# A change to a kernel

A Trainium2 kernel in raw Bass. Each change is traced through the code before it is run; then its result is given, and at the end why.

## The inputs

From the reference program:

~~~python
D_MODEL = 1024
BATCH = 1
SEQ = 512
DEPTH = 1
D_INNER = 2 * D_MODEL
SSD_HEAD_DIM = 64
SSD_HEADS = D_INNER // SSD_HEAD_DIM
SSD_GROUPS = 4
SSD_HEADS_PER_GROUP = SSD_HEADS // SSD_GROUPS
SSD_STATE = 128
CONV_WIDTH = 4
CHUNK = 128
XBC_WIDTH = D_INNER + 2 * SSD_GROUPS * SSD_STATE
DT_MIN = 0.001
DT_MAX = 0.1
POOL_WINDOWS = (2, 4, 8, 16)
POOL_GROUPS = len(POOL_WINDOWS)
POOL_WIDTH = D_MODEL
POOL_GROUP_WIDTH = POOL_WIDTH // POOL_GROUPS
N_BRANCHES = 2
D_FF = 4 * D_MODEL
N_MOD = 6
NORM_EPS = 1e-5
IN_SPLITS = (D_INNER,
             D_INNER + XBC_WIDTH,
             D_INNER + XBC_WIDTH + SSD_HEADS,
             D_INNER + XBC_WIDTH + SSD_HEADS + POOL_WIDTH)
IN_COLS = IN_SPLITS[-1] + N_BRANCHES * D_MODEL
ML_H = 4
ML_HD = D_MODEL // 8
ML_W = ML_H * ML_HD
ML_CONV = 4
ML_CHUNK = 64
ATT_H = 8
ATT_KV = 2
ATT_HD = 64
ATT_W = ATT_H * ATT_HD
WINDOW = 128
ATT_BLOCK = WINDOW
ROPE_THETA = 10000.0
MIX_W = ML_W + ATT_W
D_FF_2 = 2816
FFN_CONV = 3
def setup_inputs(seed=0):
    out = dict(first_inputs(seed))
    for name, value in second_inputs(seed + 1).items():
        if name != "x":
            out[name + "_2"] = value
    return out
def setup_inputs(seed=0):
    import zlib
    import numpy as np
    out = dict(_drawn_inputs(seed))
    spreads = {}
    factors = {'b_ada': 2.996,
     'conv_b': 8.0,
     'd_skip': 3.982,
     'ssd_norm_w': 3.702,
     'pre_mix_g_2': 4.133,
     'ml_conv_b_2': 64.0,
     'ml_i_b_2': 200.0,
     'ml_norm_g_2': 7.549,
     'attn_sinks_2': 4.611,
     'attn_norm_g_2': 4.135,
     'post_mix_g_2': 3.939,
     'pre_ffn_g_2': 2.952,
     'ffn_conv_b_2': 7.444,
     'post_ffn_g_2': 3.82}
    for name, (base, spread) in spreads.items():
        noise = np.random.default_rng([zlib.crc32(name.encode()), seed]).standard_normal(out[name].shape)
        drawn = base * np.exp(spread * noise) if base else spread * noise
        out[name] = __import__('jax').numpy.asarray(drawn.astype(out[name].dtype))
    for name, factor in factors.items():
        out[name] = (out[name] * factor).astype(out[name].dtype)
    return out
~~~

## The kernel

This version passes the check below. Parts that the changes do not touch are left out, as marked.

~~~python
from contextlib import ExitStack
import numpy as np
import concourse.bass as bass
from concourse import mybir
F32 = mybir.dt.float32
F32R = mybir.dt.float32r
ALU = mybir.AluOpType
ACT = mybir.ActivationFunctionType
AX_X = mybir.AxisListType.X
P = 128
D_MODEL = 1024
SEQ = 512
KD = D_MODEL // P
# ... lines 14 to 126 left out
def constants():
# ... lines 128 to 134 left out
    put("ones", np.ones((P, P)))
# ... lines 136 to 166 left out
def plan_steps(units):
    before, mid, end = ({u.n: [] for u in units} for _ in range(3))
# ... lines 169 to 171 left out
    def find(name, g=0):
        return at[name][g]
    def slot(s):
        return (mid, end)[s % 2][s // 2]
    def square_sums(norm, units_of):
        for pair, n in enumerate(units_of[:-1]):
            mid[n + 1].append(("sumsq", (norm, pair)))
        return [("sumsq", (norm, KD // 2 - 1))]
# ... lines 180 to 188 stand in the diff
        end[find("BC", g)] += [("silu", g)]
        mid[find("Z0", g)] += [("b_turn", g)]
    for g in range(GROUPS):
        scan = 2 * find("Z0", g) + 1
        turns = 2 * (find("X0", g + 1) if g + 1 < GROUPS else at["U"][0])
        for i in range(TC):
# ... lines 195 to 197 left out
            slot(max(scan + i + 3, turns + i)).append(("ssd_turn", (g, i)))
    for n, t in enumerate(WINDOW_ORDER):
        slot(2 * at["U"][0] + 3 + n).append(("window", t))
    slot(2 * at["U"][0] + 3 + KD).append(("window_last", 0))
    for pair in range(3):
        (mid[at["OUT"][pair + 1]] if pair < 2 else end[at["OUT"][2]]).append(("sumsq", (1, pair)))
        (mid[at["DN"][10 + 2 * pair]] if pair < 2 else end[at["DN"][13]]).append(("sumsq", (2, pair)))
    mid[at["QA0"][0]] += [("rope_k", 0)]
    end[at["GA"][0]] += [("rope_q", 0), ("rope_q", 1), ("ml_gates", 0)]
    mid[at["QK"][0]] += [("ml_scan", 0)]
    end[at["QK"][0]] += [("rope_q", 2), ("rope_q", 3), ("ml_exp", 0)]
    mid[at["QK"][1]] += [("ml_columns", 0)]
# ... lines 210 to 227 left out
    mid[wo] += all_sums(3)[:-1]
    end[wo] += [all_sums(3)[-1]]
    mid[wo + 1] += [("sumsq", (4, 0))]
    end[wo + 1] += [("sum3", 0), ("norm", 3)]
    mid[wo + 2] += [("sumsq", (4, 1))]
    end[wo + 2] += [("sumsq", (4, 2))]
    for pair in range(3):
        (mid[at["FD"][10 + 2 * pair]] if pair < 2 else end[at["FD"][13]]).append(("sumsq", (6, pair)))
    last = []
    ada_due = (at["UP"][0], at["FU"][0])
    for p, n in enumerate(ada_slots(at)):
        mid[n].append(("ada_piece", p))
        if p + 2 < 80:
            end[n].append(("ada_load", p + 2))
        if p % 8 == 7:
            (end[n] if n + 1 in ada_due else mid[n + 1]).append(("ada_sum", p // 8 + 2))
    rank = ["dt_turn", "silu", "b_turn", "ssd_out", "ssd_scores", "xs_turn", "ssd_turn", "rope_q", "ml_columns", "att_turn", "att_out",
            "att_scores", "k_turn", "att_join", "ml_out", "ml_scores"]
    for steps in (*mid.values(), *end.values()):
# ... lines 247 to 251 left out
    order = [s for u in units for s in before[u.n] + mid[u.n] + end[u.n]] + last
    return before, mid, end, last, order
BANKS_OF = {"ada_sum": "B", "dt_turn": "A", "dt_sums": "A", "seg_rows": "A", "b_turn": "A", "ssd_scores": "ABC",
            "ssd_out": "DBC", "ssd_turn": "A", "rope_k": "A", "rope_q": "A", "ml_columns": "AD", "k_turn": "A",
            "att_scores": "BC", "att_turn": "BC", "att_out": "D", "ml_scores": "BC", "ml_out": "DBACAC",
            "att_join": "A", "cross": "CADB", "sum3": "D", "norm0": "CD"}
# ... lines 258 to 260 left out
def build(nc, stream, w_ada, w_ada2, x_in, params_in, consts_in, out):
    units = plan_units()
    before, mid, end, last, order = plan_steps(units)
    bank_use, used = {}, {b: 0 for b in "ABCD"}
    for stage in [("norm0", 0), ("ada_sum", 1), ("ada_sum", 0)] + order:
        bank_use[stage] = []
# ... lines 267 to 272 stand in the diff
            banks = "AB"[item % 2]
        else:
            banks = BANKS_OF.get(name, "")
        for b in banks:
            bank_use[stage].append((b, used[b]))
            used[b] += 1
    conv_units = [u for u in units if u.name in ("X0", "X1", "BC", "QK")]
    conv_at = {(u.n, t): 2 * i + t for i, u in enumerate(conv_units) for t in range(2)}
    unit_at = {}
    for u in units:
        unit_at.setdefault(u.name, []).append(u.n)
    with ExitStack() as ctx:
# ... lines 285 to 290 stand in the diff
        par = alloc(ctx, "par", [N_PARAM])
        con = alloc(ctx, "con", [N_CONST])
        mod = alloc(ctx, "mod", [12 * KD])
        mul = alloc(ctx, "mul", [8, KD])
        half = alloc(ctx, "half", [24 * CONV_W + 24 + 8 * CONV_W + 8 + MH])
        cs = alloc(ctx, "cs", [2, KD])
        cst = alloc(ctx, "cst", [2, KD])
        with ExitStack() as s_ada:
# ... lines 299 to 301 left out
        tmp = alloc(ctx, "tmp", [4, SEQ])
        small = alloc(ctx, "small", [64])
        rstd = alloc(ctx, "rstd", [SEQ])
        with ExitStack() as s0:
            ada_first = alloc(s0, "ada_first", [2 * KD, ADA_COLS])
        with ExitStack() as s1:
            xs_tok = alloc(s1, "xs_tok", [2, TC, GW])
            with ExitStack() as s2:
# ... lines 310 to 327 left out
            with ExitStack() as s3:
                p_hi, p_lo, v_hi, v_lo = (alloc(s3, n, [KD, SEQ], F32R) for n in ("p_hi", "p_lo", "v_hi", "v_lo"))
        with ExitStack() as s4:
            f_hi, f_lo = (alloc(s4, n, [FF_HALF, SEQ], F32R) for n in ("f_hi", "f_lo"))
        with ExitStack() as s5:
# ... lines 333 to 350 left out
        with ExitStack() as s6:
            g_hi, g_lo = (alloc(s6, n, [G2_HALF, SEQ], F32R) for n in ("g_hi", "g_lo"))
            gel = alloc(s6, "gel", [SEQ])
        with ExitStack() as s7:
# ... lines 355 to 358 left out
        def sem(name):
            return ctx.enter_context(nc.semaphore(name))
# ... lines 361 to 366 left out
        first_in = [sem(f"first_in{i}") for i in range(KD)]
        x_first = [sem(f"x_first{i}") for i in range(4)]
        (par_in, hi_done, lo_done, unit_done, dve_chain, act_chain, pool_chain, ada_used, conv_a,
         conv_d, conv_t, conv_s, turned, x_ready, ysum_ready, norm_sq, norm_add, norm_rt, norm_tmp,
         norm_hi, norm_lo, cs_t, dt_f, dt_x, dt_e, dt_s, dt_acs, dt_last, seg_e, mix, pre_x, y_ready,
         y_sq, y_rs, y_norm, yt_h, yt_t, yt_l, z_t, xs_ready, b_ready, st_ready, ssd_read, gate_t, gate_used,
         win_ready, pl_hi, pl_lo, pv_hi, pv_lo, mx_t, mx_hi, mx_lo, x_back, hid_t, hid_hi, hid_lo, gel_a,
         gel_d, gel_g, hid2_t, hid2_hi, hid2_lo, kv_ready, rot_ready, qa_ready, ka_ready, sm_max, sm_exp,
         pt_ready, at_rs, at_sq, at_out, mg_x, mg_e, mg_s, col_ready, dec_ready, v_ready, ml_u,
# ... lines 376 to 382 stand in the diff
                "cs_t dt_f dt_x dt_e dt_s dt_acs dt_last seg_e mix pre_x y_ready y_sq y_rs y_norm yt_h yt_t yt_l "
                "z_t xs_ready b_ready st_ready ssd_read gate_t gate_used win_ready pl_hi pl_lo pv_hi pv_lo mx_t mx_hi "
                "mx_lo x_back hid_t hid_hi hid_lo gel_a gel_d gel_g hid2_t hid2_hi hid2_lo kv_ready rot_ready "
                "qa_ready ka_ready sm_max sm_exp pt_ready at_rs at_sq at_out mg_x mg_e mg_s col_ready dec_ready "
# ... lines 387 to 393 stand in the diff
        att_t = [prob[:, 2 * c:2 * c + 2, :].rearrange("p a (t d) -> p (a t) d", d=P) for c in range(2)]
        att_t += [prob_t[:, 2 * c:2 * c + 2, :, :].rearrange("p a r d -> p (a r) d") for c in range(2)]
        seg_rhs = [seg_first[:, c, :, :] for c in range(TC - 1)] + [seg_last[:, :, :]]
        seg_rows = yt_hi[:, 0, :].rearrange("p (c t) -> p c t", c=TC)
# ... lines 398 to 404 left out
        ident, tri, ones = cc("ident"), cc("tri"), cc("ones")
# ... lines 406 to 418 left out
        def conv_par(u, t):
# ... lines 420 to 423 left out
            c = 4 * g + 2 * u.tag[1] + t if u.name in ("X0", "X1") else 16 + 4 * t + g
            return cw_half[:, 4 * c:4 * c + 4], cb_half[:, c:c + 1]
        def mod_at(s):
            return mod[:, KD * s:KD * (s + 1)]
        acts = {"h": (h_hi, h_lo), "yT": (yt_hi, yt_lo), "pool": (p_hi, p_lo), "pv": (v_hi, v_lo),
# ... lines 429 to 435 left out
        split_norms = [n for n, v in enumerate(NORMS) if v[3] == "h"]
# ... lines 437 to 445 left out
        def chunk(c):
            return slice(P * c, P * (c + 1))
# ... lines 448 to 490 left out
        def first_slot(k):
            return tmp[:, k % 4, :]
# ... lines 493 to 504 left out
        def _(sp):
# ... lines 506 to 516 left out
            for s in (1, 0):
                for k in range(KD):
                    if s == 0:
                        sp.wait_ge(first_in[k], 16)
                    sp.dma_start(ada_first[:, KD * s + k, :],
                                 w_ada[P * k:P * (k + 1), ADA_COLS * s:ADA_COLS * (s + 1)]).then_inc(first_in[k], 16)
# ... lines 523 to 536 left out
        def _(pool):
            chain = [0]
            def link(ins):
                chain[0] += 1
                ins.then_inc(pool_chain, 1)
                pool.wait_ge(pool_chain, chain[0])
            def split_lo(u):
# ... lines 544 to 548 left out
                for a in range(0, k, LO_PIECE):
                    b = min(k, a + LO_PIECE)
                    pool.wait_ge(hi_done, high_parts(u, b))
                    nc.gpsimd.tensor_tensor(lo[:, a:b], raw[:, s, a:b], hi[:, a:b], ALU.subtract).then_inc(lo_done, 1)
            def seg_fill(i, n):
# ... lines 554 to 601 left out
            def att_hi(i, n):
                for c in range(TC):
                    pool.wait_ge(ja_hi, c + 1)
                    nc.gpsimd.tensor_tensor(h_lo[:, 4:8, chunk(c)], att_t[c], h_hi[:, 4:8, chunk(c)],
                                            ALU.subtract).then_inc(ja_lo, 1)
# ... lines 607 to 617 left out
            def odd_lows(i):
                cols = half_cols[0]
                for k in range(1, KD, 2):
                    pool.wait_ge(id_half, KD // 2 * (i - 1) + k // 2 + 1)
                    nc.gpsimd.tensor_tensor(h_lo[:, k, cols], sweep_slot(0, k), h_hi[:, k, cols],
                                            ALU.subtract).then_inc(lo_pool, 1)
            def add_residual(k, h):
                cols = half_cols[h]
                nc.gpsimd.tensor_tensor(x[:, k, cols], x[:, k, cols], ysum[:, k, cols], ALU.add).then_inc(x_pool, 1)
            def cross5():
                pool.wait_ge(x_ready, X_AT[3] + KD)
                for h in range(2):
                    for k in range(KD):
                        pool.wait_ge(z_mul, KD * h + k + 1)
                        add_residual(k, h)
            def cross6():
                for h in range(2):
                    for n, k in enumerate(BY_POOL):
                        pool.wait_ge(z_mul, 2 * KD + len(BY_POOL) * h + n + 1)
# ... lines 637 to 651 left out
        def _(pe):
# ... lines 653 to 657 left out
            def operands_ready(u):
                if u.act == "h":
                    n = sum(1 for v in split_norms if first_unit_after[v] <= u.n)
                    if u.name != "WO" and u.n not in first_unit_after.values():
                        pe.wait_ge(norm_hi, KD * n)
                        pe.wait_ge(norm_lo, KD * n)
# ... lines 664 to 733 left out
            def spread(i, h):
# ... lines 735 to 739 left out
            def idle(u, n):
                for _ in range(n):
                    nc.tensor.matmul(main[u.job0 % 4][:, 0:P], ident, ident, start=True, stop=True)
            def behind_norm(u, i, h, at_k, within_k={}):
# ... lines 744 to 752 left out
                for k in range(KD):
                    for a, w in ((h_hi, wh), (h_hi, wl), (h_lo, wh)):
# ... lines 755 to 758 left out
                        elif w is wh:
                            pe.wait_ge(*crossed(hi_half, norm_hi, i, h, k))
# ... lines 761 to 773 left out
            def square_columns(h, k):
# ... lines 775 to 777 left out
                pe.wait_ge(sq_z, KD * h + k + 1)
                for c in (2 * h, 2 * h + 1):
                    ins = nc.tensor.matmul(aux[b][:, chunk(c)], squares[:, k // 2, half_cols[k % 2]][:, P * (c % 2):P * (c % 2 + 1)],
                                           ones, start=(k == 0 and c == 2 * h), stop=(k == KD - 1 and c == 2 * h + 1))
                if k == KD - 1:
                    ins.then_inc(aux_full[b], 1)
            def cross5(u, v):
# ... lines 785 to 793 left out
                idle(v, 2)
                spread(4, 1)
                for k in range(2, KD):
                    square_columns(0, k)
                idle(v, 3)
                spread(5, 0)
# ... lines 800 to 802 left out
                behind_norm(v, 5, 0, {KD - 4: lambda: spread(5, 1)}, within)
                behind_norm(v, 5, 1, {})
            def cross6(u):
                project(u, 0)
                run(mid[u.n])
                run(end[u.n])
                project(u, 1, ((2, 3), {(2, 4): lambda: column_sums(6, 0), (3, 1): lambda: spread(6, 0)}))
                last_columns(u)
                spread(6, 1)
            def last_columns(u):
                pe.wait_ge(main_free[u.job0 % 4], u.job0 // 4 + 1)
                idle(u, 4)
                bank, full = take(("cross", 6), 2)
                pe.wait_ge(norm_add, (KD - 1) * (SPREAD.index(6) + 1) - 1)
                for c in (2, 3):
                    nc.tensor.matmul(bank[:, chunk(c)], rstd[:, chunk(c)], ones, start=(c == 2), stop=False)
                pe.wait_ge(norm_sq, squared(6) + KD)
                for c in (2, 3):
                    ins = nc.tensor.matmul(bank[:, chunk(c)], tmp[:, (KD - 1) % 2, chunk(c)], ones, start=False, stop=(c == 3))
                ins.then_inc(full, 1)
            def sum3(i, n):
                bank, full = take(("sum3", 0), 0)
                pe.wait_ge(norm_add, (KD - 1) * (SPREAD.index(3) + 1))
                nc.tensor.matmul(bank[:, :], ones, rstd[:, :], start=True, stop=True).then_inc(full, 1)
            def cross(u, v, i):
                project(u, 0)
                run(mid[u.n])
                run(end[u.n])
                project(u, 1, ((2, 3), {(2, 6): lambda: column_sums(i, 0), (3, 2): lambda: spread(i, 0)}))
                behind_norm(v, i, 0, {2: lambda: column_sums(i, 1), 5: lambda: spread(i, 1)})
                behind_norm(v, i, 1, {})
            def first_units():
# ... lines 835 to 838 left out
                    rows = min(P, u.cols)
                    pair += [(u.job0 + t, wh[:, :, P * t:P * t + rows], wl[:, :, P * t:P * t + rows], rows) for t in range(u.n_tiles)]
                def idle(n):
                    for _ in range(n):
# ... lines 843 to 851 stand in the diff
                for c in range(TC):
# ... lines 853 to 861 stand in the diff
                    for j, wh, wl, rows in pair:
                        nc.tensor.matmul(main[j][0:rows, :], wh[:, k, :], h_hi[:, k, :], start=(k == 0), stop=False)
                    pe.wait_ge(lo_done, low_pieces(units[1], k))
                    for j, wh, wl, rows in pair:
                        nc.tensor.matmul(main[j][0:rows, :], wl[:, k, :], h_hi[:, k, :], start=False, stop=False)
                    pe.wait_ge(norm_lo, k + 1)
                    for j, wh, wl, rows in pair:
                        ins = nc.tensor.matmul(main[j][0:rows, :], wh[:, k, :], h_lo[:, k, :], start=False, stop=(k == KD - 1))
                        if k == KD - 1:
                            ins.then_inc(main_full[j], 1)
            def ada_sum(s, n):
                bank, full = take(("ada_sum", s), 0)
                pe.wait_ge(ada_ready, s + 1 if s > 1 else 2 - s)
                acc = ada_acc if s > 1 else ada_first[:, KD * s, :]
                for t in range(KD):
                    ins = nc.tensor.matmul(bank[:, t:t + 1], acc[:, chunk(t)], ones[:, 0:1], start=True, stop=True)
                ins.then_inc(full, 1)
# ... lines 879 to 884 left out
            def dt_sums(i, n):
                bank, full = take(("dt_sums", 0), 0)
# ... lines 887 to 889 left out
                for c in range(TC):
                    ins = nc.tensor.matmul(bank[:, P + HEADS * c:P + HEADS * (c + 1)], ones, dta[:, c, :], start=True, stop=True)
                ins.then_inc(full, 1)
            def seg_rows_(i, n):
                bank, full = take(("seg_rows", 0), 0)
# ... lines 895 to 906 left out
            def b_turn(g, n):
                bank, full = take(("b_turn", g), 0)
                cn = conv_at[[u.n for u in conv_units if u.name == "BC"][g], 1]
# ... lines 910 to 928 left out
            def ssd_out(i, n):
# ... lines 930 to 935 left out
                else:
                    nc.tensor.matmul(bank[:, 0:1], ident, ones[:, 0:1], start=True, stop=True).then_inc(full, 1)
# ... lines 938 to 941 left out
                else:
                    nc.tensor.matmul(bank[:, 0:1], ident, ones[:, 0:1], start=True, stop=True).then_inc(full, 1)
# ... lines 944 to 950 left out
            def ssd_turn(i, n):
# ... lines 952 to 1111 left out
        def _(act):
            chain = [0]
            def link(ins):
                chain[0] += 1
                ins.then_inc(act_chain, 1)
                act.wait_ge(act_chain, chain[0])
# ... lines 1118 to 1165 left out
            def evict(u, t):
# ... lines 1167 to 1201 left out
                elif u.name == "UP":
# ... lines 1203 to 1212 left out
                    run_act(f_hi[:, k, :], tmp[:, n % 2, :], ACT.Square).then_inc(hid_hi, 1)
# ... lines 1214 to 1252 left out
                elif u.name == "FD" and u.last and u.tag[0] == 0:
# ... lines 1254 to 1265 left out
            def sumsq(item, n):
# ... lines 1267 to 1272 left out
                for k in range(2 * pair, 2 * pair + 2):
# ... lines 1274 to 1281 left out
                    if k == 0:
                        to = acc4 if i == 4 else rstd[:, :]
                    run_act(to, a[:, k, :], ACT.Square,
                            scale=weight_both[:, k:k + 1] if i == 2 else 1.0).then_inc(norm_sq, 1)
            def norm(i, n):
                bank, free = full(("sum3", 0), 0)
                run_act(rstd[:, :], bank[:, :], ACT.Sqrt, bias=NORM_EPS_OF[i], scale=1.0 / D_MODEL).then_inc(norm_rt, 1)
            def first_norm():
                act.wait_ge(both_in, 1)
# ... lines 1291 to 1299 stand in the diff
                act.sem_inc(free, 1)
                act.sem_inc(norm_rt, 1)
                split_hi(units[0])
                for c in range(TC):
# ... lines 1304 to 1309 stand in the diff
                    if k == 2:
                        split_hi(units[2])
            def root_half_of(i, h, b):
                bank, free = full(("cross", 5 if i in (4, 5) else i), b)
# ... lines 1314 to 1316 left out
            def high_of(i, k, h):
                act.wait_ge(*crossed(tmp_half, norm_tmp, i, h, k))
                run_act(h_hi[:, k, half_cols[h]], sweep_bank(h, k), ACT.Identity,
                        bias=mod_at(NORMS[i][2])[:, k:k + 1]).then_inc(hi_half if h == 0 else norm_hi, 1)
            def cross5(u, v):
                def square4(k, h):
# ... lines 1323 to 1325 left out
                    run_act(tmp[:, k % 2, cols], bank[:, 0:SEQ // 2], ACT.Square).then_inc(norm_sq if h else sq_half, 1)
                    link(run_act(ysum[:, k, cols], bank[:, 0:SEQ // 2], ACT.Copy))
                    act.sem_inc(free, 1)
                    act.sem_inc(ysum_ready if h else y_half, 1)
                def square_z(k, h):
                    act.wait_ge(x_pool, KD * h + k + 1)
                    run_act(squares[:, k // 2, half_cols[k % 2]], x[:, k, half_cols[h]], ACT.Square).then_inc(sq_z, 1)
                run(mid[u.n])
                run(end[u.n])
                run_act(small[:, 21:22], ones[:, 0:1], ACT.Sqrt)
# ... lines 1336 to 1364 left out
            def cross6(u):
                def square6(k, h):
# ... lines 1367 to 1369 left out
                    else:
                        act.wait_ge(y_half, 2 + k - (KD - 2) + 1)
                        act.wait_ge(norm_add, (KD - 1) * SPREAD.index(6) + k - 2)
                    run_act(tmp[:, k % 2, cols], ysum[:, k, cols], ACT.Square).then_inc(norm_sq if h else sq_half, 1)
# ... lines 1374 to 1380 left out
            def cross(u, v, i):
                def square(k, h):
# ... lines 1383 to 1388 left out
                    run_act(tmp[:, k % 2, cols], x[:, k, cols], ACT.Square,
                            scale=weight_both[:, k:k + 1] if i == 2 else 1.0).then_inc(norm_sq if h else sq_half, 1)
# ... lines 1391 to 1394 left out
                def high(k, h):
                    act.wait_ge(*crossed(tmp_half, norm_tmp, i, h, k))
                    run_act(h_hi[:, k, half_cols[h]], sweep_slot(h, k), ACT.Identity,
                            bias=mod_at(NORMS[i][2])[:, k:k + 1]).then_inc(hi_half if h == 0 else norm_hi, 1)
                    if h == 0 and k % 2:
                        run_act(sweep_slot(h, k), sweep_slot(h, k), ACT.Identity,
                                bias=mod_at(NORMS[i][2])[:, k:k + 1]).then_inc(id_half, 1)
# ... lines 1402 to 1419 left out
            def dt_gates(i, n):
# ... lines 1421 to 1424 left out
                run_act(edec[:, :, :], edec[:, :, :], ACT.Ln, bias=ones[:, 0:1]).then_inc(dt_e, 1)
            def dt_sums(i, n):
# ... lines 1427 to 1471 left out
            def ssd_out(i, n):
                g, c = i
                act.wait_ge(y_ready, n + 1)
                run_act(sq_out[:, :], z[:, c, :], ACT.Square, accum_out=ss[:, 0:1]).then_inc(y_sq, 1)
# ... lines 1476 to 1479 left out
            def ssd_turn(i, n):
# ... lines 1481 to 1520 left out
            def ml_gates(i, n):
# ... lines 1522 to 1524 left out
                run_act(row_e, row_e, ACT.Ln, bias=ones[0:MH, 0:1]).then_inc(mg_e, 1)
# ... lines 1526 to 1550 left out
            def square_heads(c):
                act.wait_ge(ml_h, c + 1)
# ... lines 1553 to 1559 left out
            def att_hi(i, n):
                act.wait_ge(*units_over(unit_at["WO"][0]))
                for c in range(TC):
                    act.wait_ge(ja_t, c + 1)
                    run_act(h_hi[:, 4:8, chunk(c)], att_t[c], ACT.Copy).then_inc(ja_hi, 1)
            def join(c, n):
                act.wait_ge(jn_t, c + 1)
                run_act(h_hi[:, 0:4, chunk(c)], tmp[:, c, :].rearrange("p (t d) -> p t d", t=4), ACT.Copy).then_inc(jn_hi, 1)
# ... lines 1568 to 1610 left out
        def _(dve):
            chain = [0]
            def link(ins):
                chain[0] += 1
                ins.then_inc(dve_chain, 1)
                dve.wait_ge(dve_chain, chain[0])
            stt, tt, ts = nc.vector.scalar_tensor_tensor, nc.vector.tensor_tensor, nc.vector.tensor_scalar
# ... lines 1618 to 1640 left out
            def finish_silu():
# ... lines 1642 to 1656 left out
                stt(dst, tmp[:, 2 + cn % 2, :], 1.0, acc, ALU.add, ALU.mult).then_inc(conv_s, 1)
# ... lines 1658 to 1663 left out
            def evict(u, t):
# ... lines 1665 to 1697 left out
                elif u.name == "BP":
# ... lines 1699 to 1708 left out
                    tt(p_lo[:, k, :], x[:, k, :], p_hi[:, k, :], ALU.subtract).then_inc(mx_lo, 1)
# ... lines 1710 to 1716 left out
                elif u.name == "UP":
# ... lines 1718 to 1723 left out
                    tt(f_lo[:, k, :], tmp[:, 2 + n % 2, :], f_hi[:, k, :], ALU.subtract).then_inc(hid_lo, 1)
# ... lines 1725 to 1760 left out
                elif u.name == "FU":
# ... lines 1762 to 1767 left out
                    for d in range(1, FF2_CONV):
                        wt = pc("ff_conv_w", 3 * col + 2 - d, 3 * col + 3 - d)
                        link(stt(acc[:, d:SEQ], bank[:, 0:SEQ - d], wt, acc[:, d:SEQ], ALU.mult, ALU.add))
# ... lines 1771 to 1773 left out
                    else:
# ... lines 1775 to 1778 left out
                        tt(g_lo[:, i, :], tmp[:, 2 + m % 2, :], g_hi[:, i, :], ALU.subtract).then_inc(hid2_lo, 1)
                elif u.name == "FD" and u.tag[0] == 1:
# ... lines 1781 to 1786 left out
            def add_piece(s, k, src):
# ... lines 1788 to 1791 left out
                else:
                    link(stt(acc, src, c, acc, ALU.mult, ALU.add))
# ... lines 1794 to 1801 left out
            def ada_sum(s, n):
                bank, free = full(("ada_sum", s), 0)
                b = pc("b_ada" if s < 6 else "b_ada2", KD * (s % 6), KD * (s % 6 + 1))
                link(tt(mod_at(s), bank[:, 0:KD], b, ALU.add))
                dve.sem_inc(free, 1)
                if s in (1, 4, 7, 10):
                    link(stt(mul[:, MULS[s][0], :], mod_at(s), 1.0, pc(MULS[s][1]), ALU.add, ALU.mult))
                    if s == 7:
                        link(tt(mul[:, 2, :], mul[:, 2, :], pc("norm_final"), ALU.mult))
                elif s in (8, 11):
                    link(tt(mul[:, MULS[s][0], :], mod_at(s), pc(MULS[s][1]), ALU.mult))
                elif s == 2:
                    link(ts(mul[:, 6, :], mod_at(s), 0.5, None, ALU.mult))
                dve.sem_inc(mod_ready, 1)
            def sumsq(item, n):
                i, pair = item
                to = acc4 if i == 4 else rstd[:, :]
                for k in range(max(1, 2 * pair), 2 * pair + 2):
                    dve.wait_ge(norm_sq, squared(i) + k + 1)
# ... lines 1821 to 1856 stand in the diff
                dve.sem_inc(aux_free["D"], 1)
                for k in range(KD):
                    stt(x[:, k, :], x[:, k, :], pc("norm_final", k, k + 1), rstd[:, :], ALU.mult, ALU.mult).then_inc(x_ready, 1)
            def add_square_of(i, k, h):
                cols = half_cols[h]
                if h:
                    dve.wait_ge(norm_sq, squared(i) + k + 1)
                else:
                    dve.wait_ge(sq_half, 2 * (i // 2) + k - KD + 3)
                to = (acc4 if i == 4 else rstd[:, :])[:, cols]
# ... lines 1867 to 1872 left out
            def scale_y(m_, k, h, r):
                cols = half_cols[h]
                return stt(ysum[:, k, cols], ysum[:, k, cols], mul[:, m_, k:k + 1], r[:, cols], ALU.mult, ALU.mult)
            def cross5(u, v):
                scale, shift = mul[:, NORMS[5][1], :], mod_at(NORMS[5][2])
                spread = [None, None]
                def product(k, h):
                    cols = half_cols[h]
                    if k == 0:
                        spread[h] = full(("cross", 5), 2 * h + 5)
                    if k >= 3:
                        dve.wait_ge(*low_made(5, h, k - 3))
                    ins = stt(sweep_bank(h, k), x[:, k, cols], scale[:, k:k + 1], spread[h][0][:, cols], ALU.mult, ALU.mult)
                    ins.then_inc(norm_tmp if h else tmp_half, 1)
                def low(k, h):
                    cols = half_cols[h]
                    dve.wait_ge(*crossed(hi_half, norm_hi, 5, h, k))
                    dve.wait_ge(*crossed(tmp_half, norm_tmp, 5, h, k))
                    stt(h_lo[:, k, cols], sweep_bank(h, k), shift[:, k:k + 1], h_hi[:, k, cols], ALU.add,
                        ALU.subtract).then_inc(lo_half if h == 0 else norm_lo, 1)
                def z_products(h, ks):
                    r, free = full(("cross", 5), 2 * h + 1)
                    for k in ks:
                        if k >= KD - 2:
                            dve.wait_ge(ysum_ready if h else y_half, Y_AT[4] - KD + k + 1 if h else k - KD + 3)
                        ins = scale_y(3, k, h, r)
                        if k == KD - 1:
                            link(ins)
                            dve.sem_inc(free, 1)
                            dve.sem_inc(z_mul, 1)
                        else:
                            ins.then_inc(z_mul, 1)
                run(mid[u.n])
# ... lines 1906 to 1918 left out
                dve.wait_ge(x_pool, KD)
# ... lines 1920 to 1932 left out
                dve.wait_ge(norm_lo, KD * 4)
                for b in "CADB":
                    dve.sem_inc(aux_free[b], 1)
            def cross6(u):
                def evict_half(k, h):
# ... lines 1938 to 1941 left out
                    dve.sem_inc(ysum_ready if h else y_half, 1)
                def output(h, ks):
                    cols = half_cols[h]
                    r, free = full(("cross", 6), 2 * h + 1)
                    for k in ks:
                        ins = scale_y(5, k, h, r)
                        if k in BY_POOL:
                            ins.then_inc(z_mul, 1)
# ... lines 1950 to 1969 left out
            def cross(u, v, i):
# ... lines 1971 to 1973 left out
                spread = [None, None]
# ... lines 1975 to 1981 left out
                def add_square(k, h):
                    if h == 0:
                        dve.wait_ge(sq_half, 2 * (i - 1) + k - KD + 3)
                    else:
                        dve.wait_ge(norm_sq, squared(i) + k + 1)
# ... lines 1987 to 1993 left out
                def product(k, h):
                    cols = half_cols[h]
                    if k == 0:
                        spread[h] = full(("cross", i), 2 * h + 1)
                    lag = 3 if h else 4
                    if k >= lag:
                        dve.wait_ge(*low_made(i, h, k - lag))
                    ins = stt(sweep_slot(h, k), x[:, k, cols], scale[:, k:k + 1], spread[h][0][:, cols], ALU.mult, ALU.mult)
                    if k == KD - 1 and h:
                        link(ins)
                        dve.sem_inc(spread[h][1], 1)
                        dve.sem_inc(norm_tmp, 1)
                    else:
                        ins.then_inc(norm_tmp if h else tmp_half, 1)
                def low(k, h):
# ... lines 2009 to 2011 left out
                    dve.wait_ge(*crossed(hi_half, norm_hi, i, h, k))
                    dve.wait_ge(*crossed(tmp_half, norm_tmp, i, h, k))
                    stt(h_lo[:, k, cols], sweep_slot(h, k), shift[:, k:k + 1], h_hi[:, k, cols], ALU.add,
                        ALU.subtract).then_inc(lo_half if h == 0 else norm_lo, 1)
# ... lines 2016 to 2043 left out
                dve.wait_ge(norm_lo, KD * (i + 1))
# ... lines 2045 to 2051 left out
            def dt_gates(i, n):
                dve.wait_ge(dt_e, 1)
                link(stt(dt[:, :, :], dt[:, :, :], 0.0, edec[:, :, :], ALU.max, ALU.add))
                stt(dta[:, :, :], dt[:, :, :], -1.0, each(cdec[:, 0, :], TC), ALU.mult, ALU.mult).then_inc(dt_s, 1)
            def dt_sums(i, n):
# ... lines 2057 to 2059 left out
                tt(edec[:, :, :].rearrange("p c h -> p (c h)"), bank[:, P:2 * P], acs[:, :, :].rearrange("p c h -> p (c h)"),
                   ALU.subtract).then_inc(dt_acs, 1)
# ... lines 2062 to 2116 left out
            def ssd_turn(i, n):
# ... lines 2118 to 2155 left out
            def att_scores(q, n):
# ... lines 2157 to 2170 left out
                tt(st[:, 16:20], pc("sinks", 4 * g, 4 * g + 4), st[:, 4:8], ALU.subtract).then_inc(sm_max, 1)
# ... lines 2172 to 2234 left out
            def ml_out_(c, n):
# ... lines 2236 to 2262 left out
                dve.sem_inc(ml_h, 1)
# ... lines 2264 to 2276 left out
            def gate_heads(c):
                dve.wait_ge(og_t, c + 1)
                stt(hm[:, c, :], og[:, c, :], 1.0, hm[:, c, :], ALU.add, ALU.mult).then_inc(ml_out, 1)
# ... lines 2280 to 2284 left out
            def join_lo(c):
# ... lines 2286 to 2288 left out
                tt(h_lo[:, 0:4, chunk(c)], tmp[:, c, :].rearrange("p (t d) -> p t d", t=4), h_hi[:, 0:4, chunk(c)],
                   ALU.subtract).then_inc(jn_lo, 1)
# ... lines 2291 to 2305 left out
            stages = {"silu": silu_stage, "k_turn": last_silu, "norm": norm, "sumsq": sumsq, "ada_piece": ada_piece, "ada_sum": ada_sum, "dt_turn": dt_turn, "dt_gates": dt_gates, "dt_sums": dt_sums, "seg_rows": seg_rows_,
                      "ssd_scores": ssd_scores, "ssd_out": ssd_out, "ssd_turn": ssd_turn, "window": window,
# ... lines 2308 to 2325 left out
            nc.vector.memset(nothing, 0.0)
            nc.vector.memset(eps_both, NORM_EPS * RMS_EPS)
            tt(weight_both, pc("norm_final"), pc("norm_final"), ALU.mult).then_inc(both_in, 1)
            dve.wait_ge(cs_t, 1)
            csf = cs[:, :, :].rearrange("p a k -> p (a k)")
# ... lines 2331 to 2338 stand in the diff
                if u.n in crossing:
                    if u.name == "WO":
                        cross5(u, units[u.n + 1])
                    elif u.name == "FD":
# ... lines 2343 to 2349 left out
                run(mid[u.n])
# ... lines 2351 to 2412 left out
~~~

## The check

Each version is built for the chip and then run in the instruction-level simulator with its race detector on. The run must end, and the outputs must be finite and agree with the reference within bounds. A version can fail by a data race, a semaphore race, a deadlock, NaN or inf, wrong values, a read of memory that it has not written, or a refusal by the build. The simulator fills memory that was never written with NaN and refuses most reads of bytes that still belong to an earlier tile. The race detector takes semaphore waits and drains, with what follows from them, as order. Queue order serves between TensorE's matmuls and transposes, except in the row-tile case below; on another engine it does not order a compute instruction's write after an earlier compute instruction's read, whatever the distance. It also counts as data races, when nothing orders them, two engines on one PSUM bank and 32-partition quadrant, reads included; two matmuls from different row tiles of one tiling mode into one bank and quadrant; and two Pool instructions in which different Q7 cores both read or both write the same 16 partitions, the cores being counted from each operand's start partition. A wait on an engine's compute instruction covers its earlier compute instructions. Most reads of SBUF or PSUM bytes last written under another tensor's name are refused, padding included.

## Change 1, to the kernel above

~~~diff
--- before.py
+++ after.py
@@ -180,9 +180,8 @@
     def all_sums(norm):
         return [("sumsq", (norm, pair)) for pair in range(KD // 2)]
     mid[find("X1")] += [("dt_turn", 0), ("dt_gates", 0)]
-    end[find("X1")] += [("dt_sums", 0)]
-    mid[find("BC")] += [("seg_rows", 0)]
-    end[find("BC")] += [("seg_fill", 0)]
+    mid[find("BC")] += [("dt_sums", 0)]
+    end[find("BC")] += [("seg_rows", 0), ("seg_fill", 0)]
     for g in range(GROUPS):
         for t in range(4):
             slot(2 * find("X1", g) + t).append(("xs_turn", (g, t)))
@@ -267,6 +266,8 @@
         name, item = stage
         if name == "xs_turn":
             banks = "DB"[item[1] % 2]
+        elif stage == ("ssd_turn", (0, 0)):
+            banks = "D"
         elif stage == ("cross", 5):
             banks = "CADBCADB"
         elif name == "join":
@@ -285,6 +286,8 @@
         def alloc(stack, name, shape, dt=F32):
             return stack.enter_context(nc.sbuf_tensor(name, [P] + list(shape), dt))
         x = alloc(ctx, "x", [KD, SEQ])
+        with ExitStack() as s_sq:
+            sq_first = alloc(s_sq, "sq_first", [KD, SEQ])
         h_hi, h_lo = (alloc(ctx, f"h_{s}", [KD, SEQ], F32R) for s in ("hi", "lo"))
         raw = alloc(ctx, "raw", [2, SLOT])
         w_hi, w_lo = (alloc(ctx, f"w_{s}", [2, SLOT], F32R) for s in ("hi", "lo"))
@@ -376,7 +379,7 @@
          ml_e, ml_p, ml_vw, ml_cell, ml_out, ml_sq, ml_rs, og_t, jn_t, jn_hi, jn_lo, out_done, ada_ready,
          mod_ready, both_in, ja_t, ja_hi, ja_lo, pre_s, pre_d, at_raw, seg_src, seg_hi, seg_lo, seg_set, seg_l, x_half, sq_half,
          add_half, rt_half, root_half, tmp_half, hi_half, lo_half, id_half, lo_pool,
-         y_half, z_mul, x_pool, sq_z, add_first, inv_first, ml_h) = [
+         y_half, z_mul, x_pool, sq_z, inv_first, ml_h) = [
             sem(n) for n in (
                 "par_in hi_done lo_done unit_done dve_chain act_chain pool_chain ada_used conv_a conv_d "
                 "conv_t conv_s turned x_ready ysum_ready norm_sq norm_add norm_rt norm_tmp norm_hi norm_lo "
@@ -387,7 +390,7 @@
                 "v_ready ml_u ml_e ml_p ml_vw ml_cell ml_out ml_sq ml_rs og_t jn_t jn_hi jn_lo out_done "
                 "ada_ready mod_ready both_in ja_t ja_hi ja_lo pre_s pre_d at_raw seg_src seg_hi seg_lo seg_set seg_l "
                 "x_half sq_half add_half rt_half root_half tmp_half hi_half lo_half id_half lo_pool "
-                "y_half z_mul x_pool sq_z add_first inv_first ml_h "
+                "y_half z_mul x_pool sq_z inv_first ml_h "
             ).split()]
         probs = [prob[:, :, :], og[:, 0:2, :].rearrange("p a (j k) -> p (a j) k", k=2 * P)]
         probs_t = [prob_t[:, :, :, :], og[:, 2:4, :].rearrange("p a (j r k) -> p (a j) r k", r=2, k=P)]
@@ -843,9 +846,11 @@
                         nc.tensor.matmul(main[3][:, 0:P], ident, ident, start=True, stop=True)
                 idle(16)
                 bank, full = take(("norm0", 0), 0)
-                pe.wait_ge(add_first, KD - 1)
+                pe.wait_ge(norm_sq, KD)
                 for c in range(TC):
-                    ins = nc.tensor.matmul(bank[:, chunk(c)], rstd[:, chunk(c)], ones, start=True, stop=True)
+                    for k in range(KD):
+                        ins = nc.tensor.matmul(bank[:, P * c:P * c + 1], sq_first[:, k, chunk(c)], ones[:, 0:1],
+                                               start=(k == 0), stop=(k == KD - 1))
                 ins.then_inc(full, 1)
                 bank, full = take(("norm0", 0), 1)
                 pe.wait_ge(inv_first, 1)
@@ -853,9 +858,10 @@
                     ins = nc.tensor.matmul(bank[:, chunk(c)], r_col[:, c:c + 1].to_broadcast([P, P]), ident, start=True, stop=True)
                 ins.then_inc(full, 1)
                 ada_sum(1, 0)
-                idle(20)
+                pe.wait_ge(first_in[2], 32)
+                idle(21)
                 ada_sum(0, 1)
-                idle(4)
+                idle(2)
                 for k in range(KD):
                     pe.wait_ge(norm_hi, k + 1)
                     pe.wait_ge(hi_done, high_parts(units[1], (k + 1) * units[1].cols))
@@ -1291,9 +1297,7 @@
                 run_act(weight_both, weight_both, ACT.Sqrt, bias=pc("eps2"))
                 for k in range(KD):
                     act.wait_ge(x_first[k // 2], 16)
-                    if k >= 3:
-                        act.wait_ge(add_first, k - 2)
-                    run_act(tmp[:, k % 2, :] if k else rstd[:, :], x[:, k, :], ACT.Square).then_inc(norm_sq, 1)
+                    run_act(sq_first[:, k, :], x[:, k, :], ACT.Square).then_inc(norm_sq, 1)
                 bank, free = full(("norm0", 0), 0)
                 link(run_act(root, bank[:, :].rearrange("p (c t) -> p c t", c=TC)[:, :, 0], ACT.Sqrt, bias=NORM_EPS_OF[0],
                              scale=1.0 / D_MODEL))
@@ -1304,6 +1308,7 @@
                     ins = run_act(seg_rhs[c][2 * HEADS:P, :, :], over64(cc("slot_of")[2 * HEADS:P, :], P), ACT.Copy)
                 ins.then_inc(seg_set, 1)
                 split_hi(units[1])
+                act.wait_ge(mod_ready, 2)
                 for k in range(KD):
                     act.wait_ge(norm_tmp, k + 1)
                     run_act(h_hi[:, k, :], first_slot(k), ACT.Identity, bias=mod_at(0)[:, k:k + 1]).then_inc(norm_hi, 1)
@@ -1821,36 +1826,38 @@
                     link(tt(to, to, tmp[:, k % 2, :], ALU.add))
                     dve.sem_inc(norm_add, 1)
             def first_sums():
-                for k in range(1, KD):
-                    dve.wait_ge(norm_sq, k + 1)
-                    link(tt(rstd[:, :], rstd[:, :], tmp[:, k % 2, :], ALU.add))
-                    dve.sem_inc(add_first, 1)
                 for s in (1, 0):
                     for k in range(KD):
                         dve.wait_ge(first_in[k], 16 if s else 32)
                         add_piece(s, k, ada_first[:, KD * s + k, :])
-                        if s and k == 1:
+                        if s and k == 6:
                             dve.wait_ge(norm_rt, 1)
                             nc.vector.reciprocal(r_col, root).then_inc(inv_first, 1)
+                        elif s == 0 and k == 4:
+                            ada_sum(1, 0)
                     dve.sem_inc(ada_ready, 1)
             def first_norm():
                 spread, free = full(("norm0", 0), 1)
-                for k in range(KD + 1):
-                    if k < KD:
-                        if k >= 4:
-                            dve.wait_ge(norm_lo, k - 3)
-                        ins = stt(first_slot(k), x[:, k, :], mul[:, 0, k:k + 1], spread[:, :], ALU.mult, ALU.mult)
-                        if k == KD - 1:
-                            link(ins)
-                            dve.sem_inc(free, 1)
-                            dve.sem_inc(norm_tmp, 1)
-                        else:
-                            ins.then_inc(norm_tmp, 1)
-                    if k:
-                        dve.wait_ge(norm_hi, k)
-                        dve.wait_ge(norm_tmp, k)
-                        stt(h_lo[:, k - 1, :], first_slot(k - 1), mod_at(0)[:, k - 1:k], h_hi[:, k - 1, :],
-                            ALU.add, ALU.subtract).then_inc(norm_lo, 1)
+                def product(k):
+                    if k >= 4:
+                        dve.wait_ge(norm_lo, k - 3)
+                    ins = stt(first_slot(k), x[:, k, :], mul[:, 0, k:k + 1], spread[:, :], ALU.mult, ALU.mult)
+                    if k == KD - 1:
+                        link(ins)
+                        dve.sem_inc(free, 1)
+                        dve.sem_inc(norm_tmp, 1)
+                    else:
+                        ins.then_inc(norm_tmp, 1)
+                for k in range(2):
+                    product(k)
+                ada_sum(0, 1)
+                for k in range(KD):
+                    if k + 2 < KD:
+                        product(k + 2)
+                    dve.wait_ge(norm_hi, k + 1)
+                    dve.wait_ge(norm_tmp, k + 1)
+                    stt(h_lo[:, k, :], first_slot(k), mod_at(0)[:, k:k + 1], h_hi[:, k, :],
+                        ALU.add, ALU.subtract).then_inc(norm_lo, 1)
             def norm(i, n):
                 dve.wait_ge(norm_rt, 2)
                 link(nc.vector.reciprocal(rstd[:, :], rstd[:, :]))
@@ -2331,8 +2338,6 @@
             link(stt(csf, cst[:, :, :].rearrange("p a k -> p (a k)"), 1.0, par[:, 0:2 * KD], ALU.add, ALU.mult))
             link(ts(csf, csf, 0.5, None, ALU.mult))
             first_sums()
-            for n, s in enumerate((1, 0)):
-                ada_sum(s, n)
             first_norm()
             for u in units:
                 run(before[u.n])
~~~

### Trace

1. The hunks, in order.
 - `plan_steps`: `dt_sums` moves from end X1 to mid BC, `seg_rows` from mid BC to end BC, directly ahead of `seg_fill`.
 - `build`: stage `("ssd_turn", (0, 0))` takes aux bank D instead of A.
 - Allocation: `sq_first` [8, 512] fp32 in its own stack `s_sq`, which closes before `h_hi` and `h_lo` are allocated.
 - Semaphore `add_first` leaves both the tuple and the string.
 - PE `first_units`: norm0 now sums `sq_first` over k into one column per chunk and waits `norm_sq` at 8. A wait on `first_in[2]` is added, and idle counts change.
 - ACT `first_norm`: squares go to `sq_first`, the `add_first` wait goes, and `mod_ready` >= 2 is added.
 - DVE: `first_sums` loses its adds, the reciprocal moves to s=1, k=6, `ada_sum(1, 0)` to s=0, k=4. `first_norm` makes two products ahead, then `ada_sum(0, 1)`. The main body loses its `ada_sum` loop.

2. Space and aliasing of `sq_first`. It needs 8*512*4 = 16384 bytes per partition, and its stack exits at once. `h_hi` is also [8, 512] with 4-byte elements, so peak use does not grow and `h_hi` lands on the same bytes. Could `h_hi` be written while PE still reads squares? ACT writes `h_hi[:, k, :]` in the last loop of `first_norm`. Before that ACT passes `full(("norm0", 0), 0)`, met by `ins.then_inc(full, 1)` on the last of 32 matmuls. The Trainium skill's TensorE page states that matmuls start and complete in program order, so all reads of `sq_first` are over. The write-after-write on ACT is ordered by the same path: `norm_sq` 8, PE, `full`, ACT.

3. Name checks on those bytes. PE reads `sq_first[:, k, chunk(c)]` after `pe.wait_ge(norm_sq, KD)`; ACT's eight squares each add 1, and a wait on an engine's compute instruction covers its earlier compute instructions. The first norm's readers of `h_hi[:, k, :]` wait `norm_hi` k+1, posted by a write of all 512 columns. No printed reader meets bytes under the old name.

4. The new matmul. The stationary operand is [128, 128] fp32, the moving `ones[:, 0:1]` is [128, 1] fp32, the output `bank[:, P*c:P*c+1]` is [128, 1]. Both operands are plain fp32, as in `ada_sum`. For c=0, k=0 starts and k=7 stops at column 0; for c=1 the start clears the bank's written bits, which the PSUM page says leaves data alone. Group 0 is complete by then, so column 0 survives. The last group fills column 384. ACT reads `[:, :, 0]` of the (c t) view: columns 0, 128, 256, 384, exactly those written. Each output row m is the sum over partitions and k of squares of token m, the quantity the old row sum gave.

5. Does anything lose data by `rstd` and `tmp` no longer being written at the start? Later norms write `to = ... rstd[:, :]` with k == 0 before adding. DVE's first products fill `tmp` slots 0 to 3 themselves. `norm_sq` still rises by 8, so the later bases `squared(i)` keep their start. No printed line outside the diff waits `add_first`.

6. DVE and PE in the start phase, as a possible cycle. DVE: pieces s=1, k=0..6, then `wait_ge(norm_rt, 1)`. That needs ACT's root, which needs PE's first norm0, which needs only `norm_sq`. ACT's squares need only x and their start waits. Next `inv_first` releases PE to bank D. DVE finishes k=7 and posts `ada_ready` 1; PE's `ada_sum(1, 0)` waits `2 - s` = 1 and fills bank B. DVE takes s=0, k=0..4, then waits that fill, which depends on nothing later. It frees B. PE waits `first_in[2]` 32, the second load on that semaphore; SP issues it only after the first reached 16, so the two increments are not confused. PE's `ada_sum(0, 1)` takes B a second time after the free, and waits `ada_ready` 2, posted after s=0, k=7. The chain runs forward.

7. Memory in that overlap: PE reads `ada_first[:, 8, :]` for s=1 while DVE accumulates s=0 pieces; the source is `ada_first[:, 0..7, :]`. The accumulator printed in PE is `ada_first[:, KD * s, :]`, so index 8 against index 0. They are disjoint. Banks: DVE reads D for products while PE writes B and main[3], so no common bank.

8. `first_norm` on DVE. `product(0)`, `product(1)` read `mul[:, 0]`, written by `ada_sum(1, 0)` under `link`. Then `ada_sum(0, 1)` writes `mod_at(0)` linked and raises `mod_ready` to 2. Could ACT read the shift early, now that `norm_tmp` reaches 2 before it? The added `act.wait_ge(mod_ready, 2)` stands ahead of its loop, which closes it.
 Loop: k=0 makes product 2, waits `norm_hi` 1, makes low 0. k=2 makes product 4 into slot 0, waiting `norm_lo` 1, posted at k=0; `norm_hi` 1 was already waited, so ACT's read of slot 0 is done. k=5 makes product 7 after `norm_lo` 4, frees D, and `norm_tmp` is 8. k=6, 7 make only lows. Waits on `norm_hi` k+1 need ACT at product k, already issued. No cycle, and slots are never reused early.

9. Moved plan steps. `dt_sums` in mid BC follows `dt_gates` in mid X1; `seg_rows` follows it in end BC; `seg_fill` is appended after `seg_rows`. Scans start at `2 * find("Z0", 0) + 1`, after the BC unit. Bank numbers for A come from `order`, the same lists that the engines run, so counts follow the move. The sort at 247-251 and the stage bodies are left out; nothing printed makes mid BC too late.

10. `ssd_turn (0, 0)` on D. `bank_use` counts D's uses in the same order, so the take waits for the previous D user, such as an `xs_turn` or an `ssd_out`. The turn rank comes last in its slot, so those users are issued earlier on every engine. The stage body is left out; the printed bookkeeping holds.

11. Weighing. The riskiest new access is `sq_first` under `h_hi`, closed by ACT's wait on the fill of norm0's first bank. Next is the early `norm_tmp`, closed by `mod_ready` 2. Unseen bodies of the moved stages leave some doubt. The forecast is a version that runs to the end with right values.

Verdict before the run: it passes the check (chance of passing: 83 in 100).

### Result

The version passed the check. It also gave the right result on a Trainium2 chip.

## Why change 1 passed

A near version failed with a data race:

~~~text
RaceCondition: Single-core race (core 0)
WRITE(mod) without proper synchronization with prior op READ(mod) which is Activation instruction #20, but this WRITE is only synchronized with Activation instructions through #12.
Prior Instruction I-13088 : ACT Activation wait:S[norm_tmp]>=1 out=[dt.float32r@h_hi_set:[[4096, 128], [1, 512]]] in=[dt.float32@tmp_set:[[2048, 128], [1, 512]], dt.float32@mod_set:[[96, 128], [1, 1]], 1, 0] func=ActivationFunctionType.Identity  update:S[norm_hi]++1
[cut]
~~~

From that version to this one:

~~~diff
--- before.py
+++ after.py
@@ -267,4 +267,6 @@
         if name == "xs_turn":
             banks = "DB"[item[1] % 2]
+        elif stage == ("ssd_turn", (0, 0)):
+            banks = "D"
         elif stage == ("cross", 5):
             banks = "CADBCADB"
@@ -1307,4 +1309,5 @@
                 ins.then_inc(seg_set, 1)
                 split_hi(units[1])
+                act.wait_ge(mod_ready, 2)
                 for k in range(KD):
                     act.wait_ge(norm_tmp, k + 1)
~~~

The place most likely to break is the new order in DVE's `first_norm`. `for k in range(2): product(k)` now comes before `ada_sum(0, 1)`, so `norm_tmp` can reach 2 before `link(tt(mod_at(s), bank[:, 0:KD], b, ALU.add))` has written the shift. Before the change both `ada_sum` calls preceded `first_norm`, so `norm_tmp` also implied the shift.

ACT's `run_act(h_hi[:, k, :], first_slot(k), ACT.Identity, bias=mod_at(0)[:, k:k + 1])` reads that shift. The line that keeps it right is `act.wait_ge(mod_ready, 2)`: `ada_sum(1, 0)` brings `mod_ready` to 1 and `ada_sum(0, 1)` to 2, the increment following the linked write.

The near version lacks that wait. Its message names the pair's read as an ACT Identity with `wait:S[norm_tmp]>=1`, input `mod_set`, output `h_hi_set`, raced by a WRITE(mod). The writer's instruction is not printed; it is likely `ada_sum(0, 1)` on DVE. The rule comes from the message: the write is synchronized only through Activation #12, while the read is #20.

The other large risk, `h_hi` over the bytes of `sq_first`, is closed because ACT passes `full(("norm0", 0), 0)`, signalled after the last of the 32 matmuls that read the squares.

The trace in hindsight. Step 8 decided it: it asked whether ACT could read the shift early and closed that with `act.wait_ge(mod_ready, 2)`, which the near version's race confirms. The slot, `norm_lo` and `norm_tmp` counts in that step recount correctly.

Step 10 goes beyond the printed code where it says "The turn rank comes last in its slot": the printed `rank` list has `ssd_turn` seventh of sixteen, with nine names after it, and the sort that uses it is left out.

Steps 9 and 10 rested on left-out stage bodies, and step 9's claim that the scans come after BC rested on the unprinted unit order. The pass settles those doubts for this version in the simulator, and the chip run gave the right result. No chip run of the near version is shown.

To carry over. When a producer's steps are reordered so that a semaphore rises earlier, check each other operand that its waiter reads, such as a bias, for a wait of its own on that operand's writer.
